# A change to a kernel

A Trainium2 kernel in raw Bass. Each change is traced through the code before it is run; then its result is given, and at the end why.

## The inputs

From the reference program:

~~~python
D_MODEL = 2048
BATCH = 1
SEQ = 256
DEPTH = 2
HEAD_DIM = 128
ROPE_THETA = 10000.0
NORM_EPS = 1e-6
A_HEADS = 8
A_WIDTH = A_HEADS * HEAD_DIM
DIL_CONFIGS = ((128, 1), (512, 4), (2048, 16))
B_HEADS = 4
B_VDIM = 2 * HEAD_DIM
B_WIDTH = B_HEADS * B_VDIM
Q_BLOCK = 128
C_HEADS = D_MODEL // HEAD_DIM
C_WIDTH = C_HEADS * HEAD_DIM
MOBA_BLOCK = 256
MOBA_TOPK = 3
MOBA_Q_CHUNK = 16
AB_IN = 3 * A_WIDTH + 3 * B_WIDTH + (A_WIDTH + B_WIDTH)
C_IN = 4 * C_WIDTH
N_AB = (DEPTH + 1) // 2
N_C = DEPTH // 2
DEPTH_2 = 1
GRID_W = 64
CTX_LEN = 256
EPS = 1e-6
D_SGU = D_MODEL // 4
SGU_HEADS = 4
SGU_HD = D_SGU // SGU_HEADS
SGU_CHUNK = 128
D_MLSTM = D_MODEL // 2
MLSTM_HEADS = 4
MLSTM_HD = D_MLSTM // MLSTM_HEADS
MLSTM_CHUNK = 128
QK_CONV = 3
D_POOL = D_MODEL // 4
POOL_WINDOWS = (2, 4, 8, 16)
POOL_GC = D_POOL // len(POOL_WINDOWS)
N_GATES = 2 * 2 * MLSTM_HEADS
OFF_U = 0
OFF_V = OFF_U + D_SGU
OFF_P = OFF_V + D_SGU
OFF_Q = OFF_P + D_POOL
OFF_O = OFF_Q + D_MLSTM
def setup_inputs(seed=0):
    out = dict(first_inputs(seed))
    for name, value in second_inputs(seed + 1).items():
        if name != "x":
            out[name + "_2"] = value
    return out
def setup_inputs(seed=0):
    import zlib
    import numpy as np
    out = dict(_drawn_inputs(seed))
    spreads = {}
    factors = {'norm_ab': 3.896,
     'subln_ab': 7.206,
     'norm_c': 8.0,
     'final_norm': 2.671,
     'ctx_2': 4.337,
     'c_ctx_2': 4.682,
     'ada_b_2': 2.958,
     'norm_mix_2': 4.111,
     'norm_ffn_2': 19.4,
     'sgu_norm_2': 8.0,
     'sgu_b_2': 4.645,
     'mlstm_norm_2': 41.325,
     'pool_scale_2': 3.379,
     'qk_conv_2': 3.021}
    for name, (base, spread) in spreads.items():
        noise = np.random.default_rng([zlib.crc32(name.encode()), seed]).standard_normal(out[name].shape)
        drawn = base * np.exp(spread * noise) if base else spread * noise
        out[name] = __import__('jax').numpy.asarray(drawn.astype(out[name].dtype))
    for name, factor in factors.items():
        out[name] = (out[name] * factor).astype(out[name].dtype)
    return out
~~~

## The kernel

This version passes the check below. Parts that the changes do not touch are left out, as marked.

~~~python
import math
from contextlib import ExitStack
import numpy as np
import concourse.bass as bass
from concourse import mybir
F32, F32R, BF16 = mybir.dt.float32, mybir.dt.float32r, mybir.dt.bfloat16
I32, U32 = mybir.dt.int32, mybir.dt.uint32
ALU, ACT, AX = mybir.AluOpType, mybir.ActivationFunctionType, mybir.AxisListType
P = 128
S = 256
T = S // P
D = 2048
K = D // P
HD = 128
EPS = 1e-6
NEG = -1e30
N = 512
# ... lines 18 to 21 left out
PRE = 4
GRID_W, WINDOWS = 64, (2, 4, 8, 16)
MH, MD = 4, 256
U_AT, V_AT, PL_AT, Q_AT, O_AT, K_AT, VM_AT, G_AT = 0, 512, 1024, 1536, 2560, 3584, 4608, 5632
PH, PK, NK = 8, 16, 128
# ... lines 27 to 49 left out
def window_tables():
    rows, cols = S // GRID_W, GRID_W
    both = []
    for w in WINDOWS:
        bound = lambda n: (np.clip(np.arange(n) - w // 2, 0, n), np.clip(np.arange(n) - w // 2 + w, 0, n))
        (rlo, rhi), (clo, chi) = bound(rows), bound(cols)
        r, c = np.arange(S) // cols, np.arange(S) % cols
# ... lines 57 to 61 left out
def kernel_body(nc, A, out):
    ctx = ExitStack()
    with ctx:
# ... lines 65 to 67 left out
        XT_AT = X_AT + 16384
        RAW_AT = XT_AT + 32768
        WS_AT = RAW_AT + 32768
# ... lines 71 to 80 left out
        def sem(name):
            return ctx.enter_context(nc.semaphore(name))
        h = at("h", [P, T, 4 * D], H_AT)
        h_r = at("h_r", [P, T, 4 * D], H_AT, F32R)
        x = at("x", [P, T, D], X_AT)
        xt_hi = at("xt_hi", [P, K, S], XT_AT, F32R)
        xt_lo = at("xt_lo", [P, K, S], XT_AT + 16384, F32R)
        raw = at("raw", [P, RAW, KC, N], RAW_AT)
        w_hi = at("w_hi", [P, WS, N], WS_AT, F32R)
        w_lo = at("w_lo", [P, WS, N], WS_AT + 8192, F32R)
        ada_ring = at("ada_ring", [P, 2, D], RAW_AT + 16384)
        xn = at("xn", [P, T, D], WS_AT)
        eye = const("eye_sb", [P, P])
        ones = const("ones", [P, P])
        small = const("small", [P, 64])
# ... lines 96 to 106 left out
        m_row = [const(f"m_row{i}", [P, D]) for i in range(2)]
# ... lines 108 to 123 left out
        row_w = at("row_w", [P, D], m_row1_at)
        ctx_raw = at("ctx_raw", [P, T, D], XT_AT)
        ctx_xn = at("ctx_xn", [P, T, D], XT_AT + 16384)
        xc_hi, xc_lo = (at(n, [P, K, S], H_AT + 16384 + i * 32768, F32R) for i, n in enumerate(("xc_hi", "xc_lo")))
        xn2 = at("xn2", [P, T, D], RAW_AT + 16384)
# ... lines 129 to 146 left out
        acc = [at(f"acc{i}", [P, D], WS_AT + 16384 + i * 8192) for i in range(2)] + [at(f"acc{i + 2}", [P, D], m_row1_at - 8192 + i * 8192) for i in range(2)]
# ... lines 148 to 175 left out
        junk = at("junk", [P, T, N], WS_AT + 28672)
        parts = at("parts", [P, T, 3, D], H_AT + 40960, BF16)
        rest = at("rest", [P, 2, 512], RAW_AT + 24576)
        hf_rows = nc.dram_tensor("hf_rows", (3, S, D), BF16, kind="Internal").ap()
        key_s = [at(f"key_s{t}", [P, 16, NK], H_AT + 8192 + t * 8192) for t in range(T)]
        key_tail = at("key_tail", [P, 4, NK], XT_AT)
        pq_t = [at(f"pq_t{i}", [P, T, 4, P], H_AT + 24576 + i * 4096) for i in range(2)]
        less = [at(f"less{t}", [P, 4, NK], o) for t, o in ((0, WS_AT + 16384), (1, XT_AT + 26624))]
# ... lines 184 to 198 left out
        keys = at("keys", [P, 2, NK], RAW_AT + 31744)
# ... lines 200 to 211 left out
        row_ring = const("row_ring", [P, 2, D], BF16)
# ... lines 213 to 215 left out
        u_ring = at("u_ring", [P, 4, D], WS_AT)
        placed_w = [at(f"placed_w{t}", [P, NK, P], o) for t, o in ((0, H_AT), (1, XT_AT))]
        v_raw = [at(f"v_raw{i}", [P, D], o) for i, o in enumerate((WS_AT + 16384, WS_AT + 24576, first_const, first_const + 8192))]
# ... lines 219 to 222 left out
        xe = [at(f"xe{t}", [P, D], XT_AT + t * 8192) for t in range(T)]
        last_w = at("last_w", [P, D], XT_AT + 16384)
        gated = at("gated", [P, T, N], H_AT)
        bank = ctx.enter_context(nc.psum_tensor("bank", [P, 8, 512], F32))
        x_landed = [sem(f"x_landed{i}") for i in range(4)]
# ... lines 228 to 234 stand in the diff
        chunk_multiplied = sem("chunk_multiplied")
        ada_landed = [sem(f"ada_landed{i}") for i in range(2)]
        ada_used = sem("ada_used")
        evacuated = sem("evacuated")
        norm_step, act_step = sem("norm_step"), sem("act_step")
        blocks_turned, hi_written, lo_written = sem("blocks_turned"), sem("hi_written"), sem("lo_written")
        second_ready = sem("second_ready")
        roped, qk_turned, qk_copied, scored, shifted = sem("roped"), sem("qk_turned"), sem("qk_copied"), sem("scored"), sem("shifted")
        exped, weighed, p_turned, p_copied, mixed, mix_taken = (sem(n) for n in ("exped", "weighed", "p_turned", "p_copied", "mixed", "mix_taken"))
        names = """silu_done acc_summed row_taken gates_multiplied ml_a ml_row ml_exp conv_turned convolved conv_silu conv_scaled
# ... lines 245 to 256 stand in the diff
        block = ctx.enter_context(nc.Block())
        plan = {}
        chunks = tiles = 0
        for name, n in (("ab_in", 16), ("ab_out", 4), ("c_in", 16), ("c_out", 4)):
            plan[name] = dict(n=n, c0=chunks, t0=tiles)
            chunks += n * Q
            tiles += n
        weights = {"ab_in": A["w_in_ab"][0], "ab_out": A["w_out_ab"][0], "c_in": A["w_in_c"][0], "c_out": A["w_out_c"][0]}
        for name, n, first in (("ctx", 4, K_AT), ("lat", 11, 0), ("mix_out", 4, 0), ("wq", 4, 0)):
            plan[name] = dict(n=n, c0=chunks, t0=tiles, **{"from": first})
            chunks += n * Q
            tiles += n + n % 2
        weights.update(ctx=A["w_in_2"][0], lat=A["w_in_2"][0], mix_out=A["w_out_2"][0], wq=A["peer_wq_2"][0])
# ... lines 270 to 280 stand in the diff
            w = weights[g["name"]].rearrange("(q k p) n -> q p k n", k=KC, p=P)
            def tile(n, dt):
                for q in range(Q):
                    c = g["c0"] + Q * n + q
                    sp.wait_ge(raw_used, KC * (c + 1))
                    sp.dma_start(raw[:, q % RAW, :, :], w[order[q]][:, :, dt(n)]).then_inc(w_landed[q % RAW], 16)
            with sp.Fori(0, g["n"]) as n:
                tile(n, lambda n: bass.ds(n * N + g.get("from", 0), N))
        def pairs_then_rest(eng, n, body, start=0):
            m = (n - start) // 2
            if m:
                with eng.Fori(0, m) as i:
# ... lines 293 to 296 left out
        def take_h(act, g, n, s):
            act.wait_ge(chunk_multiplied, PRE + g["c0"] * KC + K * (n + 1))
            act.sem_inc(passed, 1)
            for t in range(T):
                last = act.activation(h[:, t, bass.ds(n * N + g.get("to", 0), N)], bank[:, 2 * s + t, :], ACT.Copy)
            last.then_inc(evacuated, 1)
        def gemm_act(act, g, take=False):
# ... lines 304 to 314 left out
            if take:
                take_h(act, g, g["n"] - 1, (g["n"] - 1) % 2)
                if g["n"] % 2:
                    act.sem_inc(evacuated, 1)
# ... lines 319 to 349 left out
        def newton(dve, r, root, v, tmp):
            dve.reciprocal(r, root)
            dve.drain()
            dve.tensor_tensor(tmp, r, r, ALU.mult)
            dve.drain()
            dve.tensor_tensor(tmp, tmp, v, ALU.mult)
            dve.drain()
# ... lines 357 to 374 stand in the diff
        def x_turn_pe(pe, v, i):
            if v:
                pe.wait_ge(evacuated, PRE + plan["ab_out"]["t0"] + i // 2 + 1)
            else:
                pe.wait_ge(x_landed[i // 2], 16)
            if i >= 2:
# ... lines 381 to 410 left out
        def layer_norm_act(act, v, s):
# ... lines 412 to 418 left out
            if s == 6:
                if v:
                    act.wait_ge(evacuated, PRE + plan["ab_out"]["t0"] + 4)
                    act.activation(h[:, 1, 6144:6144 + D], x[:, 1, :], ACT.Square, accum_out=small[:, 1:2])
# ... lines 423 to 425 left out
                act.activation(h[:, 0, 6144:6144 + D], x[:, 0, :], ACT.Square, accum_out=small[:, 0:1]).then_inc(act_step, 1)
            if s == 13:
                act.wait_ge(norm_step, PRE + 3 * v + 1)
                act.activation(small[:, 4:4 + T], small[:, 2:2 + T], ACT.Sqrt).then_inc(act_step, 1)
            if s == K + WS:
                act.wait_ge(norm_step, PRE + 3 * v + 3)
        def layer_norm_dve(dve, v, s):
# ... lines 433 to 439 left out
            if v == 0 and s == 7:
                for i in range(4):
                    dve.wait_ge(x_landed[i], 16)
                dve.tensor_tensor_reduce(h[:, 1, 6144:6144 + D], x[:, 1, :], x[:, 1, :], 1.0, 0.0, ALU.mult, ALU.add, small[:, 1:2])
                dve.drain()
            if s == 10:
                dve.wait_ge(act_step, PRE + 2 * v + 1)
                dve.tensor_scalar(small[:, 2:2 + T], small[:, 0:T], 1.0 / D, EPS, ALU.mult, ALU.add).then_inc(norm_step, 1)
            if s == 15:
                dve.wait_ge(act_step, PRE + 2 * v + 2)
                newton(dve, small[:, 6:6 + T], small[:, 4:4 + T], small[:, 2:2 + T], small[:, 62:62 + T])
                dve.drain().then_inc(norm_step, 2)
# ... lines 452 to 473 left out
        def ada_pool(pool):
            w = A["ada_w_2"][0].rearrange("(k p) n -> k p n", p=P)
            def load(i, g, k):
                pool.wait_ge(ada_used, PRE + i - 1)
                pool.dma_start(ada_ring[:, i % 2, :], w[k, :, g * D:(g + 1) * D]).then_inc(ada_landed[i % 2], 16)
            pool.wait_ge(x_landed[3], 16)
            pool.dma_start(c_col[:, :, :], A["c_cols"]).then_inc(c_landed, 16)
            load(0, 0, 0)
            load(1, 0, 1)
            for dst, src in ((lam_in, "lam_ab"), (rope_cos, "rope_cos"), (rope_sin, "rope_sin"), (dil_neg, "dilated_neg"),
                             (dil_count, "dilated_count"), (cau_neg, "causal_neg"), (g_c, "norm_c"), (ada_bias, "ada_b_cols"),
                             (g_mix, "norm_mix_2"), (g_ffn, "norm_ffn_2"), (wg, "w_gates")):
                pool.dma_start(dst[:, :, :] if len(dst.shape) == 3 else dst[:, :], A[src]).then_inc(const_landed, 16)
            pool.dma_start(gate_b[:, :], A["b_gate_2"].partition_broadcast(P)).then_inc(const_landed, 16)
            pool.dma_start(subln[:, :], A["subln_ab"].rearrange("a n -> (a n)").partition_broadcast(P)).then_inc(const_landed, 16)
# ... lines 489 to 508 left out
        def modulate(dve, i, v, k, to, last=True):
# ... lines 510 to 547 left out
        def layer_sp(sp, L):
            g = L["into"]
            w = weights[g["name"]].rearrange("(q k p) n -> q p k n", k=KC, p=P)
            for n in range(16):
                at_ = L["groups"][n // 4][COLUMNS[n % 4]]
                for q in range(Q):
                    c = g["c0"] + Q * n + q
                    if L["name"] == "ab" and n == 0 and q < 4:
                        sp.dma_start(x[:, :, q * N:(q + 1) * N], A["x"][0].rearrange("(t p) d -> p t d", p=P)[:, :, q * N:(q + 1) * N]).then_inc(x_landed[q], 16)
                    sp.wait_ge(raw_used, KC * (c + 1))
                    sp.dma_start(raw[:, q % RAW, :, :], w[q][:, :, at_:at_ + N]).then_inc(w_landed[q % RAW], 16)
# ... lines 559 to 561 left out
            for i in range(4 * Q):
                n, kk = out_slot(KC * i)
                sp.wait_ge(raw_used, KC * (g["c0"] + i + 1))
                sp.dma_start(raw[:, i % RAW, :, :], w[(kk // KC + first) % Q][:, :, n * N:(n + 1) * N]).then_inc(w_landed[i % RAW], 16)
        def layer_act(act, L):
            g = L["into"]
            for s in range(256):
# ... lines 569 to 573 left out
                if L["name"] == "ab" and s == 2:
                    act.wait_ge(rows_cleared, 1)
                    act.dma_start(acc[2][0:1, :], A["ada_b_rows"][:, 0, :]).then_inc(bias_row_landed, 16)
# ... lines 577 to 600 left out
        def layer_pe(pe, L):
# ... lines 602 to 616 left out
            for s in range(64):
# ... lines 618 to 630 left out
                if n == 0 and kk % 2 == 0:
                    pe.wait_ge(y_low, L["p0"] + kk // 2 + 1)
                multiply_pe(pe, g, s, n, kk, y_block)
        def layer_dve(dve, L):
# ... lines 635 to 664 left out
            if not ab:
                dve.drain().then_inc(row_summed, 1)
            g = L["out"]
            for s in range(64):
# ... lines 669 to 676 left out
                if not ab:
                    if s in (16, 28):
                        sum_cols_dve(dve, (s - 16) // 12, 1)
                    if s == 28:
# ... lines 681 to 683 left out
                        last.then_inc(mod_ready, 1)
                    ctx_norm_dve(dve, s)
                split_lo_dve(dve, g, s)
                if ab and s == 6:
                    dve.wait_ge(bias_row_landed, 16)
# ... lines 689 to 752 left out
        def rope_dve(dve, L, p, c):
            pr = pair(L, p)
            src = h[:, :, pr[c]:pr[c] + 256].rearrange("p t (h d) -> p t h d", h=2)
# ... lines 756 to 765 left out
            dve.tensor_tensor(src, src, r, ALU.add).then_inc(roped, 1)
        def turn_qk_pe(pe, L, p):
# ... lines 768 to 770 left out
            if p % 2 == 0 and pr["n"]:
                pe.wait_ge(y_low, pr["n"])
# ... lines 773 to 837 left out
        def turn_p_pe(pe, L, p):
            pr = pair(L, p)
            pe.wait_ge(weighed, PRE + pr["n"] + 1)
            if p % 2:
                pe.wait_ge(y_low, pr["n"])
# ... lines 843 to 864 left out
        def square_act(act, L, p):
# ... lines 866 to 869 left out
            last.then_inc(mix_squared, 1)
        def vary_dve(dve, p):
            dve.wait_ge(mix_squared, p + 1)
            dve.tensor_scalar(stat[:, 22:24], stat[:, 20:22], 1.0 / 256, EPS, ALU.mult, ALU.add).then_inc(mix_varied, 1)
        def root_act(act, p):
            act.wait_ge(mix_varied, p + 1)
            act.activation(stat[:, 24:26], stat[:, 22:24], ACT.Sqrt).then_inc(mix_rooted, 1)
        def weigh_z_pool(pool, i):
            if LAYER["ab"]["groups"][i]["kind"] == "difference":
# ... lines 879 to 881 left out
                pool.tensor_tensor(z, z, wide(subln[:, :].unsqueeze(1).unsqueeze(1), [P, T, 2, 256]), ALU.mult).then_inc(z_weighed, 1)
        def out_dve(dve, L, p):
            pr = pair(L, p)
            if pr["kind"] == "difference":
                dve.wait_ge(mix_rooted, p + 1)
# ... lines 887 to 890 left out
                dve.wait_ge(z_weighed, p // 2 + 1)
# ... lines 892 to 902 left out
        def turn_y_pe(pe, L, p):
# ... lines 904 to 910 left out
            last.then_inc(y_turned, 1)
        def y_high_act(act, L, p):
            pr = pair(L, p)
            act.wait_ge(y_turned, pr["n"] + 1)
            act.activation(h_r[:, :, pr["q"]:pr["q"] + 256], bank[:, 4, :].rearrange("p (t n) -> p t n", t=T), ACT.Copy).then_inc(y_high, 1)
        def y_low_dve(dve, L, p):
            pr = pair(L, p)
            dve.wait_ge(y_high, pr["n"] + 1)
            dve.tensor_tensor(h_r[:, :, pr["k"]:pr["k"] + 256], bank[:, 4, :].rearrange("p (t n) -> p t n", t=T),
                              h_r[:, :, pr["q"]:pr["q"] + 256].bitcast(F32), ALU.subtract).then_inc(y_low, 1)
# ... lines 921 to 941 left out
        def sum_row_pe(pe, i):
            pe.wait_ge(bias_row_landed, 16 * (i - 1))
            pe.wait_ge(row_summed, i - 1)
            for c in range(4):
                last = pe.matmul(bank[:, 4 + c, :], ones[:, :], acc[i][:, c * 512:(c + 1) * 512], start=True, stop=True)
            last.then_inc(row_multiplied, 1)
        def take_row_act(act, i):
            act.wait_ge(row_multiplied, i + 1)
            act.activation(m_row[i][:, :].rearrange("p (c n) -> p c n", c=4), bank[:, 4:8, :], ACT.Copy).then_inc(row_taken, 1)
# ... lines 951 to 973 left out
        def square_first_act(act, src, spare):
            act.activation(spare[:, 0, :], src[:, 0, :], ACT.Square, accum_out=small[:, 0:1]).then_inc(act_step, 1)
        def square_second_dve(dve, u, src, spare):
            dve.tensor_tensor_reduce(spare[:, 1, :], src[:, 1, :], src[:, 1, :], 1.0, 0.0, ALU.mult, ALU.add, small[:, 1:2])
            dve.drain()
            dve.wait_ge(act_step, PRE + 2 * u + 1)
            dve.tensor_scalar(small[:, 2:2 + T], small[:, 0:T], 1.0 / D, EPS, ALU.mult, ALU.add).then_inc(norm_step, 1)
        def root_both_act(act, u):
            act.wait_ge(norm_step, PRE + 3 * u + 1)
            act.activation(small[:, 4:4 + T], small[:, 2:2 + T], ACT.Sqrt).then_inc(act_step, 1)
        def root_both_dve(dve, u):
            dve.wait_ge(act_step, PRE + 2 * u + 2)
            newton(dve, small[:, 6:6 + T], small[:, 4:4 + T], small[:, 2:2 + T], small[:, 62:62 + T])
            dve.drain().then_inc(norm_step, 2)
        def normalise_one_act(act, u, t, src, to):
            act.wait_ge(norm_step, PRE + 3 * u + 3)
            act.activation(to[:, t, :], src[:, t, :], ACT.Copy, scale=small[:, 6 + t:7 + t]).then_inc(second_ready, 1)
        def ctx_norm_act(act, s):
            if s == 5:
                act.dma_start(ctx_raw[:, :, :], A["ctx_2"][0].rearrange("(t p) d -> p t d", p=P)).then_inc(ctx_landed, 16)
# ... lines 994 to 998 left out
            if s == 28:
                act.dma_start(row_w[:, :], A["final_norm"].partition_broadcast(P)).then_inc(aux_landed, 16)
                for dst, src in ((flip, "flip"), (order_neg, "order_neg"), (conv_w, "qk_conv_2"), (sgu_b, "sgu_b_2")):
                    act.dma_start(dst[:, :] if len(dst.shape) == 2 else dst[:, :, :], A[src]).then_inc(ctx_landed, 16)
            if s in (29, 31):
                normalise_one_act(act, 2, (s - 29) // 2, ctx_raw, ctx_xn)
            if s == 34:
                act.wait_ge(mod_ready, 1)
# ... lines 1007 to 1243 left out
        def ctx_conv_dve(dve, i):
            src, dst = bank[:, 4 + i % 4, 0:S], conv_c[i % 2]
# ... lines 1246 to 1412 left out
        def conv_dve(dve, i):
            b = conv_blocks()[i][3]
            src, dst = bank[:, 4 + i % 4, 0:S], conv[i % 2]
# ... lines 1416 to 1494 left out
        def ml_start_pe(pe):
# ... lines 1496 to 1504 left out
            pe.wait_ge(cols_taken, 8)
            pe.wait_ge(coefs_taken, 2)
# ... lines 1507 to 1562 left out
        def unit_act(act, ci):
            us = units(ci)
            u0 = 8 * ci
            for j in range(10):
# ... lines 1567 to 1573 left out
                if ci and j >= 2:
# ... lines 1575 to 1578 left out
                    last = act.activation(square_y[j % 2][:, :], h[:, t, Q_AT + hh * MD:Q_AT + (hh + 1) * MD], ACT.Square,
                                          accum_out=small[:, 40 + 4 * t + hh:41 + 4 * t + hh])
# ... lines 1581 to 1617 left out
        def mixers_pe(pe):
            pe.wait_ge(evacuated, PRE + plan["lat"]["t0"] + 12)
            pe.wait_ge(aux_landed, 16 * 6)
# ... lines 1621 to 1652 left out
        def mix_turn_pe(pe, p):
# ... lines 1654 to 1656 left out
            if p >= 4:
                pe.wait_ge(lo_written, PRE + NG * 4 + p - 3)
                pe.wait_ge(y_ready, 2 * (p - 3))
# ... lines 1660 to 1683 left out
        def mix_gemm_dve(dve):
            g = plan["mix_out"]
            dve.wait_ge(out_square, 1)
            dve.tensor_scalar(small[:, 16:24], small[:, 40:48], 1.0 / MD, EPS, ALU.mult, ALU.add).then_inc(out_root, 1)
# ... lines 1688 to 1701 left out
            dve.drain().then_inc(row_summed, 1)
            dve.wait_ge(chunk_multiplied, PRE + g["c0"] * KC + K * 4)
            take_gated(dve, 3, 1)
        def norm_y_dve(dve):
# ... lines 1706 to 1708 left out
            for half in range(2):
                for t in range(T):
                    for hh in (2 * half, 2 * half + 1):
                        y, o = (h[:, t, a + hh * MD:a + (hh + 1) * MD] for a in (Q_AT, O_AT))
                        dve.scalar_tensor_tensor(y, y, small[:, 32 + 4 * t + hh:33 + 4 * t + hh], o, ALU.mult, ALU.mult).then_inc(y_ready, 1)
# ... lines 1714 to 1724 left out
        def mix_gemm_act(act):
            g = plan["mix_out"]
            act.wait_ge(out_root, 1)
            act.activation(small[:, 24:32], small[:, 16:24], ACT.Sqrt).then_inc(out_root, 1)
# ... lines 1729 to 1740 left out
            for dst, src in ((keys, "peer_keys_2"), (count16, "count16")):
                act.dma_start(dst[:, :] if len(dst.shape) == 2 else dst[:, :, :], A[src]).then_inc(keys_landed, 16)
            square_tile_act(act, 3)
        def square_tile_act(act, n):
# ... lines 1745 to 1748 left out
            if n == 3:
                last.then_inc(act_step, 1)
                act.wait_ge(norm_step, PRE + 16)
                act.activation(small[:, 4:4 + T], small[:, 2:2 + T], ACT.Sqrt).then_inc(act_step, 1)
        def ffn_rms_dve(dve):
            dve.wait_ge(act_step, PRE + 11)
            dve.tensor_reduce(small[:, 0:T], small[:, 16:24].rearrange("p (t n) -> p t n", t=T), AX.X, ALU.add)
            dve.drain()
            dve.tensor_scalar(small[:, 2:2 + T], small[:, 0:T], 1.0 / D, EPS, ALU.mult, ALU.add).then_inc(norm_step, 1)
            dve.wait_ge(act_step, PRE + 12)
# ... lines 1759 to 1762 left out
            last.then_inc(norm_step, 2)
        def ffn_turn_pe(pe, i):
            if i == 0:
                pe.wait_ge(norm_step, PRE + 18)
# ... lines 1767 to 1809 left out
        def store_parts_act(act):
# ... lines 1811 to 1813 left out
            act.dma_start(count128[:, :], A["count128"]).then_inc(keys_landed, 16)
# ... lines 1815 to 1941 left out
        def name_experts(dve, t):
# ... lines 1943 to 1967 left out
            dve.scalar_tensor_tensor(expert_f[:, t, :], side[:, t, 0, :], float(NK), side[:, t, 1, :], ALU.mult, ALU.add)
# ... lines 1969 to 1973 left out
        def gate_dve(dve, t):
            g3 = gate_f[:, t, :].rearrange("p (h k) -> p h k", h=PH)
            dve.wait_ge(gate_exped, t + 1)
            dve.tensor_reduce(gate_s[:, 8 * t:8 * t + 8], g3, AX.X, ALU.add)
# ... lines 1978 to 1982 left out
        def take_choice_dve(dve, t):
            o = slice(t * P, (t + 1) * P)
# ... lines 1985 to 1990 left out
            dve.drain().then_inc(idx_ready, 1)
# ... lines 1992 to 2024 left out
        TOK = 8
        PASSES = S // TOK
        def rows_slot(j):
            return row_ring[64 * (j % 2):64 * (j % 2) + 3, j // 2 % 2, :]
        def experts_pool(pool):
            half = PASSES // T
            def passes(i0):
                with pool.Fori(0, half) as i:
                    for b in range(2):
                        n0 = TOK * (i + i0) + 4 * b
                        pool.tensor_copy(idx4[b][:, :], idx[:, bass.ds(n0, 4)]).then_inc(indices_copied, 1)
                        pool.wait_ge(indices_copied, 2 * (i + i0) + b + 1)
                        pool.sem_inc(passed_pool, 1)
                        for j in range(4):
                            pool.wait_ge(halves_read, 2 * PRE + 2 * (n0 + j) - 6)
                            pool.sem_inc(passed_pool, 1)
                            pool.indirect_dma_start(u_ring[:, j, :], None, A["peer_u_2"][0],
                                                    bass.IndirectOffsetOnAxis(ap=idx4[b][:, j:j + 1], axis=0)).then_inc(u_landed[j], 16)
            pool.wait_ge(rings_free, 1)
            for t in range(T):
                pool.wait_ge(idx_ready, t + 1)
                passes(t * half)
        def experts_sp(sp):
            sp.wait_ge(hf_stored, 48)
            sp.wait_ge(rings_free, 1)
            with sp.Fori(0, PASSES) as i:
                for j in range(TOK):
                    sp.wait_ge(half_spread, 2 * PRE + 2 * (TOK * i + j) - 6)
                    sp.dma_start(rows_slot(j), hf_rows[:, bass.ds(TOK * i + j, 1), :].rearrange("a o d -> (a o) d")).then_inc(rows_landed[j % 4], 16)
        GATE_PASS, TURN_PASS = 13, 14
        def experts_pe(pe):
            def row(m, j):
                n = TOK * m + j
                pe.wait_ge(rows_landed[j % 4], 16 * (2 * m + j // 4 + 1))
                for hf in range(2):
                    pe.wait_ge(halves_read, 2 * PRE + 2 * n + hf - 1)
# ... lines 2061 to 2064 left out
                    last.then_inc(half_spread, 1)
            def place(m, j):
                n = TOK * m + j
                if j % 4 == 0:
                    pe.wait_ge(weights_taken, PRE + 2 * m + j // 4 - 1)
                pe.wait_ge(one_hot, PRE + n + 1)
                pe.matmul(bank[:, 4 + j // 4, (j % 4) * P:(j % 4 + 1) * P], hot_side1[:, j % 4, :], hot_side0[:, j % 4, :],
                          start=True, stop=True).then_inc(placed, 1)
# ... lines 2073 to 2082 left out
            with pe.Fori(0, PASSES - 1 - TURN_PASS) as i:
                tokens(i + TURN_PASS, TOK + 2)
            tokens(PASSES - 1, TOK)
        def experts_act(act):
            def take(g, t, b):
                act.wait_ge(placed, PRE + 4 * g + 4)
                act.sem_inc(passed, 1)
                act.activation(placed_w[t][:, :, bass.ds(4 * g - t * P, 4)], bank[:, 4 + b, :].rearrange("p (j c) -> p c j", j=4),
                               ACT.Copy).then_inc(weights_taken, 1)
            def mark(m, j):
                n = TOK * m + j
                at_ = bass.ds(n, 1)
                act.wait_ge(placed, PRE + n - 3)
                act.sem_inc(passed, 1)
# ... lines 2097 to 2101 left out
            def weigh(m, j):
                n = TOK * m + j
                act.wait_ge(halves_read, 2 * PRE + 2 * n + 2)
                act.activation(act_out[:, j:j + 1], act_in[:, j:j + 1], ACT.Gelu_apprx_tanh, bias=act_half[:, j:j + 1])
                act.drain()
                act.activation(hot_side0[:, j % 4, :], hot_side0[:, j % 4, :], ACT.Copy, scale=act_out[:, j:j + 1]).then_inc(one_hot, 1)
# ... lines 2108 to 2116 left out
            half = PASSES // T
            act.wait_ge(idx_ready, 1)
# ... lines 2119 to 2125 left out
            act.wait_ge(idx_ready, 2)
# ... lines 2127 to 2130 left out
            tokens(PASSES - 1, 1, 1, TOK)
            take(2 * PASSES - 1, T - 1, 1)
        def experts_dve(dve):
            def dot(m, j):
                n = TOK * m + j
                dve.wait_ge(u_landed[j % 4], 16 * (2 * m + j // 4 + 1))
                for hf in range(2):
                    u = u_ring[:, j % 4, hf * 1024:(hf + 1) * 1024]
                    dve.wait_ge(half_spread, 2 * PRE + 2 * n + hf + 1)
                    dve.tensor_tensor_reduce(u, u, bank[:, 2 * hf:2 * hf + 2, :].rearrange("p b n -> p (b n)"), 1.0, 0.0,
                                             ALU.mult, ALU.add, (act_in, act_half)[hf][:, j:j + 1]).then_inc(halves_read, 1)
            later = choose_later_dve(dve)
            half = PASSES // T
# ... lines 2144 to 2154 left out
            with dve.Fori(0, PASSES - half) as i:
                for j in range(TOK):
                    dot(i + half, j)
        def passes_of_blocks(eng, body):
            body(0, True)
            with eng.Fori(0, NK // 4 - 1) as i:
# ... lines 2161 to 2172 stand in the diff
            def four(m, first):
                for j in range(4):
                    b = 4 * m + j
                    act.wait_ge(values_multiplied, 2 * PRE + 4 * b - 4)
                    act.sem_inc(passed, 1)
                    for t in range(T):
                        last = act.activation(vw_hi[:, j % 2, t * P:(t + 1) * P], placed_w[t][:, bass.ds(b, 1), :].rearrange("p o n -> p (o n)"), ACT.Copy)
                    last.then_inc(vw_high, 1)
                    act.wait_ge(v_landed[j], 16 * (m + 1))
                    for c in range(4):
                        act.wait_ge(values_multiplied, 2 * PRE + 4 * b + c - 3)
                        act.activation(w_hi[:, c, :], v_raw[j][:, c * N:(c + 1) * N], ACT.Copy).then_inc(values_high, 1)
            passes_of_blocks(act, four)
        def values_dve(dve):
            def four(m, first):
                for j in range(4):
                    b = 4 * m + j
                    dve.wait_ge(vw_high, PRE + b + 1)
                    dve.sem_inc(passed, 1)
                    for t in range(T):
                        o = slice(t * P, (t + 1) * P)
                        last = dve.tensor_tensor(vw_lo[:, j % 2, o], placed_w[t][:, bass.ds(b, 1), :].rearrange("p o n -> p (o n)"),
                                                 vw_hi[:, j % 2, o].bitcast(F32), ALU.subtract)
                    last.then_inc(vw_low, 1)
                    for c in range(4):
# ... lines 2198 to 2210 stand in the diff
                    b = 4 * m + j
                    pe.wait_ge(vw_low, PRE + b + 1)
                    for c in range(4):
                        pe.wait_ge(values_split, PRE + 4 * b + c + 1)
                        for t in range(T):
                            o = bank[:, 4 * t + c, :]
# ... lines 2217 to 2220 left out
                        last.then_inc(values_multiplied, 1)
            passes_of_blocks(pe, four)
        def pe_program(pe):
            pe.sem_inc(chunk_multiplied, PRE)
            for s_ in (blocks_turned, qk_turned, scored, p_turned, mixed, placed):
                pe.sem_inc(s_, PRE)
            for s_ in (half_spread, values_multiplied):
                pe.sem_inc(s_, 2 * PRE)
# ... lines 2229 to 2234 left out
            pe.wait_ge(ml_taken, 8)
            update_pe(pe, 16, 0)
            pe.wait_ge(upd_taken, 24)
            unit_pe(pe, 1)
            mix_gemm_pe(pe)
# ... lines 2240 to 2249 stand in the diff
            act.dma_start(eye[:, :], A["eye"]).then_inc(eye_landed, 16)
            act.dma_start(g_ab[:, :], A["norm_ab"]).then_inc(eye_landed, 16)
            layer_act(act, LAYER["ab"])
            layer_act(act, LAYER["c"])
            ctx_gemm_act(act)
            lat_gemm_act(act)
            ml_start_act(act)
            unit_act(act, 0)
            update_act(act, 16, 0)
            unit_act(act, 1)
            mix_gemm_act(act)
            wq_act(act)
# ... lines 2262 to 2273 stand in the diff
            for s_ in (evacuated, norm_step, lo_written, roped, shifted, weighed, mix_taken, one_hot, values_split, vw_low, ada_used):
                dve.sem_inc(s_, PRE)
            dve.memset(ones[:, :], 1.0)
            dve.memset(acc[2][:, :], 0.0).then_inc(rows_cleared, 1)
            layer_dve(dve, LAYER["ab"])
# ... lines 2279 to 2283 left out
            update_dve(dve, 16, 0)
            unit_dve(dve, 1)
            mix_gemm_dve(dve)
            ffn_rms_dve(dve)
            wq_dve(dve)
# ... lines 2289 to 2309 stand in the diff
        @block.scalar
        def _(act):
            act_program(act)
        @block.gpsimd
        def _(pool):
            ada_pool(pool)
            experts_pool(pool)
        @block.sync
        def _(sp):
            for name in ("ab", "c"):
                layer_sp(sp, LAYER[name])
            stream_sp(sp, plan["ctx"])
            lat_gemm_sp(sp)
            stream_sp(sp, plan["mix_out"], [MIX_ORDER[KC * q] // KC for q in range(Q)])
# ... lines 2324 to 2332 stand in the diff
    keep = ("x", "w_in_ab", "w_out_ab", "w_in_c", "w_out_c", "subln_ab", "final_norm", "ctx_2", "ada_w_2", "w_in_2", "w_out_2",
            "peer_wq_2", "peer_u_2", "peer_v_2", "norm_final_2")
    a = {k: i[k] for k in keep}
    a.update({k: _columns(i[k]) for k in ("norm_ab", "norm_c", "norm_mix_2", "norm_ffn_2")})
    a["lam_ab"] = i["lam_ab"][0].T
    a["c_cols"] = np.stack([_columns(i["c_2"]), _columns(i["c_ctx_2"])], 1)
    a["ada_b_cols"] = _columns(i["ada_b_2"]).reshape(P, 6, K)
    a["ada_b_rows"] = i["ada_b_2"].reshape(1, 6, D)[:, 2::3, :]
# ... lines 2341 to 2350 left out
def kernel(**inputs):
# ... lines 2352 to 2355 left out
    A = {k: nc.dram_tensor(f"in_{k}", v.shape, mybir.dt.from_np(v.dtype), kind="ExternalInput").ap() for k, v in arrays.items()}
    out = nc.dram_tensor("out", (1, S, D), F32, kind="ExternalOutput").ap()
    kernel_body(nc, A, out)
    result = run_bass_kernel_spmd(nc, [{f"in_{k}": v for k, v in arrays.items()}], core_ids=[0])
    return result.results[0]["out"]
~~~

## The check

Each version is built for the chip and then run in the instruction-level simulator with its race detector on. The run must end, and the outputs must be finite and agree with the reference within bounds. A version can fail by a data race, a semaphore race, a deadlock, NaN or inf, wrong values, a read of memory that it has not written, or a refusal by the build. The simulator fills memory that was never written with NaN and refuses most reads of bytes that still belong to an earlier tile.

## Change 1, to the kernel above

~~~diff
--- before.py
+++ after.py
@@ -228,7 +228,6 @@
         eye_landed, c_landed, const_landed, aux_landed = (sem(n) for n in ("eye_landed", "c_landed", "const_landed", "aux_landed"))
         w_landed = [sem(f"w_landed{i}") for i in range(RAW)]
         out_stored = sem("out_stored")
-        stage_done = sem("stage_done")
         passed, passed_pool = sem("passed"), sem("passed_pool")
         raw_used = sem("raw_used")
         hi_ready = sem("hi_ready")
@@ -245,12 +244,12 @@
             upd_weighed upd_multiplied upd_taken ml_weighted ml_scored ml_taken ml_mixed ml_exponent ml_exped ml_scaled
             mix_ready mix_multiplied mix_scaled mix_gelu mix_square out_root out_square full_ready part_copied part_rest part_low
             back_turned hf_stored pq_copied pq_turned keys_copied keys_scored gate_shifted gate_exped chosen chosen_turned
-            rings_free half_spread halves_read placed one_hot weights_taken values_free indices_copied values_high values_split values_multiplied vw_high vw_low gelued wg_ready idx_ready mix_squared mix_varied mix_rooted z_weighed y_turned y_high y_low row_summed rows_cleared bias_row_landed row_multiplied x_scaled mod_ready gates_added decays_spread coefs_taken k_turned cols_taken y_ready sgu_landed"""
+            rings_free half_spread halves_read placed one_hot weights_taken indices_copied values_high values_split values_multiplied vw_high vw_low gelued wg_ready idx_ready mix_squared mix_varied mix_rooted z_weighed y_turned y_high y_low row_summed rows_cleared bias_row_landed row_multiplied x_scaled mod_ready gates_added decays_spread coefs_taken k_turned cols_taken y_ready last_added last_squared last_root last_rooted out_scaled sgu_landed"""
         (silu_done, acc_summed, row_taken, gates_multiplied, ml_a, ml_row, ml_exp, conv_turned, convolved, conv_silu, conv_scaled,
          upd_weighed, upd_multiplied, upd_taken, ml_weighted, ml_scored, ml_taken, ml_mixed, ml_exponent, ml_exped, ml_scaled,
          mix_ready, mix_multiplied, mix_scaled, mix_gelu, mix_square, out_root, out_square, full_ready, part_copied, part_rest, part_low,
          back_turned, hf_stored, pq_copied, pq_turned, keys_copied, keys_scored, gate_shifted, gate_exped, chosen, chosen_turned,
-         rings_free, half_spread, halves_read, placed, one_hot, weights_taken, values_free, indices_copied, values_high, values_split, values_multiplied, vw_high, vw_low, gelued, wg_ready, idx_ready, mix_squared, mix_varied, mix_rooted, z_weighed, y_turned, y_high, y_low, row_summed, rows_cleared, bias_row_landed, row_multiplied, x_scaled, mod_ready, gates_added, decays_spread, coefs_taken, k_turned, cols_taken, y_ready, sgu_landed) = (sem(n) for n in names.split())
+         rings_free, half_spread, halves_read, placed, one_hot, weights_taken, indices_copied, values_high, values_split, values_multiplied, vw_high, vw_low, gelued, wg_ready, idx_ready, mix_squared, mix_varied, mix_rooted, z_weighed, y_turned, y_high, y_low, row_summed, rows_cleared, bias_row_landed, row_multiplied, x_scaled, mod_ready, gates_added, decays_spread, coefs_taken, k_turned, cols_taken, y_ready, last_added, last_squared, last_root, last_rooted, out_scaled, sgu_landed) = (sem(n) for n in names.split())
         rows_landed = [sem(f"rows_landed{i}") for i in range(4)]
         u_landed = [sem(f"u_landed{i}") for i in range(4)]
         v_landed = [sem(f"v_landed{i}") for i in range(4)]
@@ -270,11 +269,6 @@
         plan["ctx"]["to"] = K_AT
         for name in plan:
             plan[name]["name"] = name
-        stages = {"pe": 0, "act": 0, "dve": 0}
-        def end_of_stage(eng, who):
-            stages[who] += 1
-            eng.drain().then_inc(stage_done, 1)
-            eng.wait_ge(stage_done, 3 * stages[who])
         def wide(ap, shape):
             return ap.broadcast_to(shape)
         def stream_sp(sp, g, order=range(Q)):
@@ -357,18 +351,6 @@
             dve.tensor_scalar(tmp, tmp, -0.5, 1.5, ALU.mult, ALU.add)
             dve.drain()
             dve.tensor_tensor(r, r, tmp, ALU.mult)
-        def rstd_act(act, src, u):
-            act.activation(xn[:, 0, :], src[:, 0, :], ACT.Square, accum_out=small[:, 0:1]).then_inc(act_step, 1)
-            act.wait_ge(norm_step, PRE + 3 * u + 1)
-            act.activation(small[:, 4:4 + T], small[:, 2:2 + T], ACT.Sqrt).then_inc(act_step, 1)
-        def rstd_dve(dve, u, src):
-            dve.tensor_tensor_reduce(xn[:, 1, :], src[:, 1, :], src[:, 1, :], 1.0, 0.0, ALU.mult, ALU.add, small[:, 1:2])
-            dve.drain()
-            dve.wait_ge(act_step, PRE + 2 * u + 1)
-            dve.tensor_scalar(small[:, 2:2 + T], small[:, 0:T], 1.0 / D, EPS, ALU.mult, ALU.add).then_inc(norm_step, 1)
-            dve.wait_ge(act_step, PRE + 2 * u + 2)
-            newton(dve, small[:, 6:6 + T], small[:, 4:4 + T], small[:, 2:2 + T], small[:, 62:62 + T])
-            dve.drain().then_inc(norm_step, 1)
         def group(xt, g):
             return xt[:, (g % GQ) * 4:(g % GQ) * 4 + 4, (g // GQ) * P:(g // GQ + 1) * P]
         LATE = (38, 42, 46, 50, 55, 59)
@@ -2161,12 +2143,15 @@
                 body(i + 1, False)
         def values_sp(sp):
             table = A["peer_v_2"][0].rearrange("(b p) d -> b p d", p=P)
-            sp.wait_ge(values_free, 1)
             def four(m, first):
                 for j in range(4):
                     b = 4 * m + j
                     if not first:
                         sp.wait_ge(values_split, PRE + 4 * b - 12)
+                    elif j < 2:
+                        sp.wait_ge(halves_read, 2 * PRE + 2 * (S - 1 + j))
+                    elif j == 2:
+                        sp.wait_ge(weights_taken, PRE + 2 * PASSES)
                     sp.dma_start(v_raw[j][:, :], table[bass.ds(b, 1)].rearrange("o p d -> p (o d)")).then_inc(v_landed[j], 16)
             passes_of_blocks(sp, four)
         def values_act(act):
@@ -2198,13 +2183,35 @@
                         dve.wait_ge(values_high, PRE + 4 * b + c + 1)
                         dve.tensor_tensor(w_lo[:, c, :], v_raw[j][:, c * N:(c + 1) * N], w_hi[:, c, :].bitcast(F32), ALU.subtract).then_inc(values_split, 1)
             passes_of_blocks(dve, four)
-            dve.wait_ge(values_multiplied, 2 * PRE + 4 * NK)
-            for t in range(T):
-                sums = bank[:, 4 * t:4 * t + 4, :].rearrange("p b n -> p (b n)")
-                dve.tensor_tensor(xe[t][:, :], sums, m_row[1][:, :], ALU.mult)
-            dve.drain()
-            for t in range(T):
-                dve.tensor_tensor(x[:, t, :], x[:, t, :], xe[t][:, :], ALU.add)
+            for c in range(4):
+                dve.wait_ge(values_multiplied, 2 * PRE + 4 * (NK - 1) + c + 1)
+                cols = slice(c * N, (c + 1) * N)
+                for t in range(T):
+                    dve.tensor_tensor(xe[t][:, cols], bank[:, 4 * t + c, :], m_row[1][:, cols], ALU.mult)
+                dve.drain()
+                for t in range(T):
+                    dve.tensor_tensor(x[:, t, cols], x[:, t, cols], xe[t][:, cols], ALU.add).then_inc(last_added, 1)
+        def last_norm_act(act):
+            act.dma_start(last_w[:, :], A["norm_final_2"].partition_broadcast(P)).then_inc(aux_landed, 16)
+            for c in range(4):
+                cols = slice(c * N, (c + 1) * N)
+                for t in range(T):
+                    act.wait_ge(last_added, T * c + t + 1)
+                    last = act.activation(xe[t][:, cols], x[:, t, cols], ACT.Square, accum_out=small[:, 16 + 4 * t + c:17 + 4 * t + c])
+            act.drain().then_inc(last_squared, 1)
+            act.wait_ge(last_root, 1)
+            act.activation(small[:, 4:4 + T], small[:, 2:2 + T], ACT.Sqrt).then_inc(last_rooted, 1)
+        def last_norm_dve(dve):
+            dve.wait_ge(last_squared, 1)
+            dve.tensor_reduce(small[:, 0:T], small[:, 16:24].rearrange("p (t n) -> p t n", t=T), AX.X, ALU.add)
+            dve.drain()
+            dve.tensor_scalar(small[:, 2:2 + T], small[:, 0:T], 1.0 / D, EPS, ALU.mult, ALU.add).then_inc(last_root, 1)
+            dve.wait_ge(last_rooted, 1)
+            newton(dve, small[:, 6:6 + T], small[:, 4:4 + T], small[:, 2:2 + T], small[:, 62:62 + T])
+            dve.wait_ge(aux_landed, 16 * 7)
+            dve.drain()
+            for t in range(T):
+                dve.scalar_tensor_tensor(x[:, t, :], x[:, t, :], small[:, 6 + t:7 + t], last_w[:, :], ALU.mult, ALU.mult).then_inc(out_scaled, 1)
         def values_pe(pe):
             def four(m, first):
                 for j in range(4):
@@ -2240,10 +2247,7 @@
             wq_pe(pe)
             choose_turn_pe(pe, 0)
             experts_pe(pe)
-            end_of_stage(pe, "pe")
             values_pe(pe)
-            end_of_stage(pe, "pe")
-            end_of_stage(pe, "pe")
         def act_program(act):
             for s_ in (hi_ready, act_step, hi_written, qk_copied, exped, p_copied, gelued, weights_taken, values_high, vw_high):
                 act.sem_inc(s_, PRE)
@@ -2262,12 +2266,8 @@
             gate_exp_act(act, 0)
             act.wait_ge(keys_landed, 48)
             experts_act(act)
-            end_of_stage(act, "act")
             values_act(act)
-            end_of_stage(act, "act")
-            act.dma_start(last_w[:, :], A["norm_final_2"].partition_broadcast(P)).then_inc(aux_landed, 16)
-            rstd_act(act, x, 6)
-            end_of_stage(act, "act")
+            last_norm_act(act)
         def dve_program(dve):
             dve.sem_inc(raw_used, RAW * KC)
             dve.sem_inc(halves_read, 2 * PRE)
@@ -2289,21 +2289,12 @@
             choose_dve(dve)
             dve.sem_inc(rings_free, 1)
             experts_dve(dve)
-            end_of_stage(dve, "dve")
-            dve.sem_inc(values_free, 1)
             values_dve(dve)
-            end_of_stage(dve, "dve")
-            rstd_dve(dve, 6, x)
-            dve.wait_ge(aux_landed, 16 * 7)
-            for t in range(T):
-                dve.scalar_tensor_tensor(x[:, t, :], x[:, t, :], small[:, 6 + t:7 + t], last_w[:, :], ALU.mult, ALU.mult)
-            end_of_stage(dve, "dve")
+            last_norm_dve(dve)
         aux_ready, aux_summed, ctx_landed, keys_landed = (sem(n) for n in ("aux_ready", "aux_summed", "ctx_landed", "keys_landed"))
-        TOTAL = [0]
         @block.vector
         def _(dve):
             dve_program(dve)
-            TOTAL[0] = stages["dve"]
         @block.tensor
         def _(pe):
             pe_program(pe)
@@ -2324,9 +2315,10 @@
             stream_sp(sp, plan["wq"])
             experts_sp(sp)
             values_sp(sp)
-            sp.wait_ge(stage_done, 3 * TOTAL[0])
-            sp.dma_start(out[0].rearrange("(t p) d -> p t d", p=P), x[:, :, :]).then_inc(out_stored, 16)
-            sp.wait_ge(out_stored, 16)
+            for t in range(T):
+                sp.wait_ge(out_scaled, t + 1)
+                sp.dma_start(out[0, t * P:(t + 1) * P, :], x[:, t, :]).then_inc(out_stored, 16)
+            sp.wait_ge(out_stored, 16 * T)
 def _columns(a):
     return np.ascontiguousarray(np.reshape(a, (-1, P)).T)
 def host_layout(i):
~~~

### Trace

1. The diff, hunk by hunk.
 - `stage_done` and `values_free` go. `last_added`, `last_squared`, `last_root`, `last_rooted` and `out_scaled` arrive, in the name string and in the tuple.
 - `end_of_stage` (drain, increment, three-engine wait) goes, as do `rstd_act` and `rstd_dve`.
 - `values_sp` trades its `values_free` wait for `halves_read` at j = 0 and 1 and `weights_taken` at j = 2.
 - The `values_dve` tail becomes per column block over `xe`, `x` and banks c and 4 + c.
 - `last_norm_act` and `last_norm_dve` are new, on `small[:, 16:24]`, `last_w`, `xe` and `x`.
 - All three engine programs lose their barriers, and the output store splits in two.

2. Names. Both lists end `y_ready last_added last_squared last_root last_rooted out_scaled sgu_landed`, and both drop `values_free`. The unpacking agrees. The net growth is three semaphores; the full total cannot be formed. No printed call to a removed helper remains.

3. `v_raw[0]` and `v_raw[1]`. `u_ring` covers `WS_AT` to +32768 in four slots of 8192 bytes, so `v_raw[0]` is slot 2 and `v_raw[1]` is slot 3. Their last users are tokens 254 and 255. `dot` increments `halves_read` twice per token above a base of 8. The j = 0 wait is 8 + 2·255 = 518, which is the end of token 254. The j = 1 wait is 520, the end of token 255. Both slots are free by then.

4. `v_raw[2]` and `v_raw[3]` lie at `first_const` and the next 8192 bytes, whose former owners are partly in omitted lines. Are those finished? The wait is `PRE + 2 * PASSES` = 4 + 64 = 68, and takes run for g = 0 to 63, one increment each, so 68 is the last take. That take waits for `placed` ≥ 4 + 256, every placing matmul, and `halves_read` has already reached 520. Users in the experts stage on PE, DVE, SP and Pool have ended. j = 3 follows on the same queue. Middle trips use `values_split` as before: for m = 1, j = 0 the wait is 4 + 16 - 12 = 8, block 0 split.

5. Writes into the `u_ring` area by compute. `w_hi` overlays slot 0. ACT's `weigh` waits for `halves_read` ≥ 8 + 2n + 2, so after token 255 the DVE reads are over. `w_lo` overlays slot 1, and DVE first waits for `vw_high` and `values_high`, which come after those ACT waits. PE's first matmul waits for `vw_low` 5 and `values_split` 5; banks 4 and 5 were read by ACT's takes, which precede `vw_high` on the FIFO, and banks 0 to 3 by DVE's dots. Those hand-overs are ordered.

6. Now ACT against itself, since its drain left with `end_of_stage(act, "act")`. The end of `experts_act` is printed: `take(2 * PASSES - 1, T - 1, 1)`. With g = 63, t = 1 it writes `placed_w[t][:, :, bass.ds(4 * g - t * P, 4)]`, token columns 252 - 128 = 124 to 127 of every block in `placed_w[1]`. No drain follows it. `act_program` goes straight on to `values_act(act)`.

7. The first values trip: b = 0. `act.wait_ge(values_multiplied, 2 * PRE + 4 * b - 4)` asks for 4, while PE set 8 at the start of its program, so it holds nothing back. `act.sem_inc(passed, 1)` is not a wait. The t = 0 activation reads `placed_w[0]`. The t = 1 activation reads `placed_w[1][:, bass.ds(b, 1), :]`, all 128 token columns of block 0, including 124 to 127.

8. Does anything order that read after the take's write? The take increments `weights_taken`; the printed waiters on it are PE's placing and now SP, not ACT. `v_landed[0]` and the `w_hi` waits come after the read. The drains inside `weigh` precede the take. Between writer and reader there is one activation on another tensor. FIFO order is issue order. The Trainium skill's VectorE page reports stale same-engine reads without a semaphore, naming a ScalarE accumulator output too, and says an intervening op removed the DVE case on silicon; it gives no such assurance for a race detector or for this ACT pair. The kernel's own practice shows the need: `weigh` places `act.drain()` between writing and reading `act_out`, and DVE drains between dependent tensor ops. The old barrier supplied exactly that drain here. The read-after-write pair is left unordered.

9. DVE's own reading of `placed_w[1]` in `vw_lo` waits for `vw_high` ≥ 5, an increment from the later activation on the same FIFO, so that path is not the weak one.

10. The tail. At c the wait is 8 + 508 + c + 1, so banks c and 4 + c are complete while PE writes c + 1 and 5 + c: different banks. `xe` and `last_w` overlay `placed_w[1]`: 512 bytes a block puts `xe` on blocks 0 to 31 and `last_w` on 32 to 47. ACT's last `w_hi` wait, 8 + 508 + 3 - 3 = 516, shows block 126 fully multiplied, so blocks 32 to 47 are no longer read when the DMA is issued.

11. Final norm. Square for (c, t) waits for `last_added` 2c + t + 1, up to 8, and its accumulator goes to `small` columns 16 to 23. A drain raises `last_squared`; DVE then reduces, drains, scales, hands over through `last_root` and `last_rooted`, and drains again before the scale column is read. `aux_landed` 112 covers `last_w`. The stores wait for `out_scaled` 1 and 2, and the end for 32.

12. Weighing. Counts, names, banks and the tail hold. The one open place is met at the first values block on every schedule: ACT reads token columns 124 to 127 of `placed_w[1]`, just written by the last take, with no drain or effective wait between. The forecast is a data race report there; the remaining doubt is whether the detector accepts ACT's in-order queue.

Verdict before the run: it fails with a data race (chance of passing: 32 in 100).

### Result

The version failed with a data race.

~~~text
RaceCondition: Single-core race (core 0)
READ(placed_w1_211) without proper synchronization with prior op WRITE(placed_w1_211) which is Activation instruction #3254, but this READ is only synchronized with Activation instructions through #3253.
Prior Instruction I-19969 : ACT Activation out=[dt.float32@placed_w1_211_set+124:[[16384, 128], [128, 128], [1, 4]]] in=[dt.float32@bank_set+2560:[[4096, 128], [1, 128], [128, 4]], 0, 1, 0] func=ActivationFunctionType.Copy  update:S[weights_taken]++1
Current Instruction I-19973 : ACT Activation out=[dt.float32r@vw_hi_216_set+128:[[512, 128], [1, 128]]] in=[dt.float32@placed_w1_211_set:[[16384, 128], [1, 128]], 0, 1, 0] func=ActivationFunctionType.Copy  update:S[vw_high]++1
~~~

## Trying a fix

Step 8 found this fault: WRITE I-19969, Activation #3254, is the last take into `placed_w[1]` at column 124. READ I-19973 is block 0's t = 1 copy to `vw_hi` offset 128, synchronized only through #3253. The removed `end_of_stage(act, "act")` held the missing ACT drain.

~~~diff
--- before.py
+++ after.py
@@ -2267,4 +2267,5 @@
             act.wait_ge(keys_landed, 48)
             experts_act(act)
+            act.drain()
             values_act(act)
             last_norm_act(act)
~~~

The drain makes the last take complete before ACT reads `placed_w[1]`, just as `weigh` orders `act_out`. It adds no semaphore, count, space or cross-engine wait. DVE's move to `w_lo` is ordered through `vw_high` and ACT's `halves_read` waits, and the new tail has drains or hand-overs between dependent operations. The remaining risk is a hidden second race around left-out tile addresses, such as `vw_hi`, or in the final norm. Chance of passing: 87 in 100.

The patched version passed the check.

The run confirms that one ACT drain between the last take and the first values block orders the pair, and that no second fault shows in the simulator; the patched version was not run on a chip. The patch cures the fault. It gives up only the possible overlap of that take with the block 0 copy from `placed_w[0]`, and keeps the rest of the change. A drain at the end of `experts_act` would serve equally.

## Why change 1 failed

The deciding rule comes from the message: ACT's issue order alone does not order a read after a write. Before the change, the drain, increment and wait of the stage barrier protected these lines.

The VectorE page supports the rule with measured stale same-engine reads. It also reports that one intervening DVE op removed staleness, and here one activation intervenes. Harm on a chip is therefore unsettled, not run.

The trace in hindsight. Steps 6 to 8 decided it, and they hold. Step 12 doubted "whether the detector accepts ACT's in-order queue"; the result settles that it does not. The patched version, with one drain added, also ran through the hand-overs of steps 3 to 5 and the tail of steps 10 and 11 without a report in the simulator. Step 4 rested on left-out lines for the former owners of `v_raw[2]` and `v_raw[3]`. Step 8's statement about `weights_taken` waiters covers printed lines only.

To carry over. When a stage barrier that contains a drain is removed, check each engine's writes before it against that same engine's reads after it, up to the next drain or wait that covers the write, as well as the cross-engine waits that replace it.
